# A change to a kernel

A Trainium2 kernel in Tile. Each change is traced through the code before it is run; then its result is given, and at the end why.

## The reference

~~~python
import numpy as np
def setup_inputs():
    batch, seq_len, vocab = 8, 1024, 8192
    logits = np.random.randn(batch, seq_len, vocab).astype(np.float32)
    labels = np.random.randint(0, vocab, (batch, seq_len)).astype(np.int32)
    return {
        "logits": logits,
        "labels": labels,
    }
def reference(logits: np.ndarray, labels: np.ndarray) -> np.ndarray:
    logits_max = np.max(logits, axis=-1, keepdims=True)
    exp_logits = np.exp(logits - logits_max)
    softmax = exp_logits / np.sum(exp_logits, axis=-1, keepdims=True)
    batch, seq_len, vocab = logits.shape
    one_hot = np.zeros_like(logits)
    batch_idx = np.arange(batch)[:, None]
    seq_idx = np.arange(seq_len)[None, :]
    one_hot[batch_idx, seq_idx, labels] = 1.0
    return (softmax - one_hot).astype(np.float32)
import numpy as _np_drawn
_drawn = setup_inputs
def setup_inputs():
    _np_drawn.random.seed(115843249)
    return _drawn()
~~~

## The kernel

This version passes the check below.

~~~python
from contextlib import ExitStack
import concourse.bass as bass
import concourse.tile as tile
from concourse import mybir
from concourse._compat import with_exitstack
P = 128
G = 2
SLOTS = 3
R = SLOTS * G
LAST = 4
@with_exitstack
def kernel_body(
    ctx: ExitStack,
    tc: tile.TileContext,
    logits: bass.AP,
    labels: bass.AP,
    out: bass.AP,
):
    nc = tc.nc
    fp32 = mybir.dt.float32
    i32 = mybir.dt.int32
    i16 = mybir.dt.int16
    Act = mybir.ActivationFunctionType
    Alu = mybir.AluOpType
    x_nv = logits.flatten_outer_dims()
    o_nv = out.flatten_outer_dims()
    N, V = x_nv.shape
    T = N // P
    B = T // G
    lab_bp = labels.rearrange("a b -> (a b)").rearrange("(b q) -> b q", q=G * P)
    x_b = x_nv.rearrange("(b p j) v -> b p j v", p=P, j=G)
    o_b = o_nv.rearrange("(b p j) v -> b p j v", p=P, j=G)
    const = ctx.enter_context(tc.tile_pool(name="const", bufs=1))
    psum = ctx.enter_context(tc.tile_pool(name="psum", bufs=1, space=bass.MemoryType.PSUM))
    X = const.tile([P, SLOTS, G, V], fp32)
    lab_raw = const.tile([B, G * P], labels.dtype)
    lab_f = const.tile([B, G, P], fp32)
    ident = const.tile([B, B], fp32)
    lab = const.tile([P, G, B], fp32)
    m, s, r = (const.tile([P, T], fp32, name=n) for n in ("m", "s", "r"))
    iota = psum.tile([P, V], i16)
    lab_ps = iota[:].bitcast(fp32)[:, :T].rearrange("p (j b) -> p j b", j=G)
    with tc.tile_critical():
        sem = tc.alloc_semaphore
        got = [[sem(f"got{i}{q}") for q in range(2)] for i in range(SLOTS)]
        put = [[sem(f"put{i}{q}") for q in range(2)] for i in range(SLOTS)]
        lab_got, dve, pe, pool = (sem(n) for n in ("lab_got", "dve", "pe", "pool"))
        count = {}
        def run(engine, waits, counter, method, **operands):
            for w in waits[:-1]:
                engine.wait_ge(*w)
            instruction = getattr(engine, method)(**operands)
            for w in waits[-1:]:
                instruction._wait_ge(*w)
            step = 16 if method == "dma_start" else 1
            instruction.then_inc(counter, step)
            count[counter.name] = count.get(counter.name, 0) + step
            return counter, count[counter.name]
        w_raw = run(nc.scalar, [], lab_got, "dma_start", out=lab_raw[:], in_=lab_bp)
        w = run(nc.gpsimd, [], pool, "memset", ap=ident[:], constant=0.0)
        w_ident = run(
            nc.gpsimd, [w], pool, "affine_select",
            out=ident[:], in_=ident[:], compare_op=Alu.not_equal, fill=1.0,
            base=0, pattern=[[-1, B]], channel_multiplier=1,
        )
        made = X[:, SLOTS - 1, G - 1, :].bitcast(i16)[:, :V]
        w_made = run(
            nc.gpsimd, [], pool, "iota", out=made, pattern=[[1, V]], base=0, channel_multiplier=0
        )
        step = mybir.dt.size(labels.dtype) // 4
        lab32 = lab_raw[:].bitcast(i32).rearrange("b (p j s) -> b j p s", j=G, s=step)
        w_lab = run(nc.vector, [w_raw], dve, "tensor_copy", out=lab_f[:], in_=lab32[:, :, :, 0])
        for j in range(G):
            w = run(
                nc.tensor, [w_ident, w_lab], pe, "transpose",
                out=lab_ps[:, j, :], in_=lab_f[:, j, :], identity=ident[:],
            )
        w_turned = run(nc.vector, [w], dve, "tensor_copy", out=lab[:], in_=lab_ps)
        w_iota = run(
            nc.vector, [w_turned, w_made], dve, "tensor_scalar",
            out=iota[:].bitcast(i32), in0=made.bitcast(i32), scalar1=0, scalar2=None, op0=Alu.bitwise_or,
        )
        def per_parity(name):
            return [sem(f"{name}{j}") for j in range(G)]
        max_of, exp_of, inv_of, scl_of, sub_of = map(per_parity, ("max", "exp", "inv", "scl", "sub"))
        def slot(k):
            return X[:, k // G, k % G, :]
        def column(a, k):
            return a[:, k : k + 1]
        def load(t):
            b, j = divmod(t, G)
            k = t % R
            after = [(put[k // G][q], t // R * 16) for q in range(G)] if t >= R else []
            after = after[j : j + 1] or [w_iota] * (t == R - 1)
            run(nc.sync, after, got[k // G][j], "dma_start", out=slot(k), in_=x_b[b, :, j, :])
        def row_max(k, n):
            run(
                nc.vector, [(got[k // G][k % G], n)], max_of[k % G], "tensor_reduce",
                out=column(m, k), in_=slot(k), axis=mybir.AxisListType.X, op=Alu.max, negate=True,
            )
        def row_exp(k, n):
            run(
                nc.scalar, [(max_of[k % G], n)], exp_of[k % G], "activation", out=slot(k),
                in_=slot(k), func=Act.Exp, bias=column(m, k), scale=1.0, accum_out=column(s, k),
            )
        def invert(k, n):
            run(
                nc.vector, [(exp_of[k % G], n)], inv_of[k % G], "reciprocal",
                out=column(r, k), in_=column(s, k),
            )
        def row_scale(k, n, c=slice(0, V)):
            run(
                nc.scalar, [(inv_of[k % G], n)], scl_of[k % G], "activation", out=slot(k)[:, c],
                in_=slot(k)[:, c], func=Act.Copy, bias=0.0, scale=column(r, k),
            )
        def subtract(k, n, label, c=slice(0, V)):
            run(
                nc.vector, [(scl_of[k % G], n)], sub_of[k % G], "scalar_tensor_tensor",
                out=slot(k)[:, c], in0=iota[:, c], scalar=label, in1=slot(k)[:, c],
                op0=Alu.is_equal, op1=Alu.subtract, reverse1=True,
            )
        def store(k, n, target, c=slice(0, V)):
            run(
                nc.scalar, [(sub_of[k % G], n)], put[k // G][k % G], "dma_start",
                out=target[:, c], in_=slot(k)[:, c],
            )
        def counter(engine, first):
            reg = engine.alloc_register(f"from{first}")
            engine.reg_mov(reg, first)
            return reg
        ROUNDS = T // R
        for t in range(T):
            load(t)
        row_max(0, 16)
        row_exp(0, 1)
        done = [counter(nc.vector, q + 1) for q in range(SLOTS)]
        landed = counter(nc.vector, 16)
        with nc.vector.Fori(0, ROUNDS * SLOTS, SLOTS) as b:
            for k in range(R):
                invert(k, done[k // G])
                if k == R - 1:
                    nc.vector.reg_add(landed, landed, 16)
                row_max((k + 1) % R, landed)
                subtract(k, done[k // G], lab[:, k % G, bass.ds(b + k // G, 1)])
            for reg in done:
                nc.vector.reg_add(reg, reg, SLOTS)
        done = [counter(nc.scalar, q + 1) for q in range(SLOTS)]
        with nc.scalar.Fori(0, ROUNDS * SLOTS, SLOTS) as b:
            for k in range(R):
                row_scale(k, done[k // G])
                if k == R - 1:
                    for reg in done[: SLOTS - 1]:
                        nc.scalar.reg_add(reg, reg, SLOTS)
                row_exp((k + 1) % R, done[(k + 1) % R // G])
                target = o_b[bass.ds(b + k // G, 1), :, k % G, :]
                store(k, done[k // G], target.rearrange("o p v -> (o p) v"))
            nc.scalar.reg_add(done[-1], done[-1], SLOTS)
        for t in range(ROUNDS * R, T - 1):
            k, n = t % R, t // G + 1
            invert(k, n)
            row_max(k + 1, 16 * (ROUNDS + 1))
            row_scale(k, n)
            row_exp(k + 1, n + k % G)
            subtract(k, n, lab[:, t % G, t // G : t // G + 1])
            store(k, n, o_b[t // G, :, t % G, :])
        k, n = (T - 1) % R, B
        invert(k, n)
        for q in range(4):
            c = slice(q * V // 4, (q + 1) * V // 4)
            row_scale(k, n, c)
            subtract(k, n + q, lab[:, G - 1, B - 1 : B], c)
        half = V // 2
        store(k, n + 1, o_b[B - 1, :, G - 1, :], slice(0, half))
        store(k, n + 3, o_b[B - 1, :, G - 1, :], slice(half, V))
        stored = {}
        for t in range(T):
            stored[t % R] = stored.get(t % R, 0) + 16
        stored[k] += 16
        for q in sorted(range(R), key=lambda q: (q - k - 1) % R):
            nc.scalar.wait_ge(put[q // G][q % G], stored[q])
_INS = ['logits', 'labels']
_OUTS = [((8, 1024, 8192), 'float32')]
def kernel(**inputs):
    import numpy as _np
    import concourse.bacc as _bacc
    import concourse.tile as _tile
    from concourse import mybir as _mybir
    from concourse.bass_utils import run_bass_kernel_spmd as _run
    nc = _bacc.Bacc("TRN2", target_bir_lowering=False, num_devices=1)
    arrays, args = {}, []
    for name in _INS:
        a = _np.ascontiguousarray(inputs[name])
        if a.dtype.kind in "iu":
            a = a.astype(_np.int64)
        arrays[f"in_{name}_dram"] = a
        args.append(nc.dram_tensor(f"in_{name}_dram", a.shape, _mybir.dt.from_np(a.dtype), kind="ExternalInput").ap())
    for i, (shape, dtype) in enumerate(_OUTS):
        dt = _mybir.dt.from_np(_np.dtype(dtype))
        args.append(nc.dram_tensor(f"out_{i}_dram", shape, dt, kind="ExternalOutput").ap())
    with _tile.TileContext(nc) as tc:
        kernel_body(tc, *args)
    r = _run(nc, [arrays], core_ids=[0])
    got = tuple(r.results[0][f"out_{i}_dram"] for i in range(len(_OUTS)))
    return got[0]
~~~

## The check

Each version is built for the chip and then run in the instruction-level simulator with its race detector on. The run must end, and the outputs must be finite and agree with the reference within bounds. A version can fail by a data race, a semaphore race, a deadlock, NaN or inf, wrong values, a read of memory that it has not written, or a refusal by the build. The simulator fills memory that was never written with NaN and refuses most reads of bytes that still belong to an earlier tile. Tile gives a tile its slot at its first write; tiles of one tag take their slots in the order in which the code first writes them, while other ready work may be reordered; a deadlock over slots is found when the kernel is built.

## Change 1, to the kernel above

~~~diff
--- before.py
+++ after.py
@@ -30,9 +30,12 @@
     lab_bp = labels.rearrange("a b -> (a b)").rearrange("(b q) -> b q", q=G * P)
     x_b = x_nv.rearrange("(b p j) v -> b p j v", p=P, j=G)
     o_b = o_nv.rearrange("(b p j) v -> b p j v", p=P, j=G)
+    X_at = -(-nc.sbuf_base // 32) * 32
+    ctx.enter_context(nc.sbuf_tensor("rows", [P, SLOTS, G, V], fp32))
+    X = nc.alloc_sbuf_tensor_at("X", [P, SLOTS, G, V], fp32, offset=X_at)
+    row_0 = nc.alloc_sbuf_tensor_at("X", [P, V], fp32, offset=X_at)
     const = ctx.enter_context(tc.tile_pool(name="const", bufs=1))
     psum = ctx.enter_context(tc.tile_pool(name="psum", bufs=1, space=bass.MemoryType.PSUM))
-    X = const.tile([P, SLOTS, G, V], fp32)
     lab_raw = const.tile([B, G * P], labels.dtype)
     lab_f = const.tile([B, G, P], fp32)
     ident = const.tile([B, B], fp32)
@@ -40,9 +43,12 @@
     m, s, r = (const.tile([P, T], fp32, name=n) for n in ("m", "s", "r"))
     iota = psum.tile([P, V], i16)
     lab_ps = iota[:].bitcast(fp32)[:, :T].rearrange("p (j b) -> p j b", j=G)
-    with tc.tile_critical():
-        sem = tc.alloc_semaphore
-        got = [[sem(f"got{i}{q}") for q in range(2)] for i in range(SLOTS)]
+    sem = tc.alloc_semaphore
+    got = [[sem(f"got{i}{q}") for q in range(2)] for i in range(SLOTS)]
+    first = nc.scalar.dma_start(out=row_0[:], in_=x_b[0, :, 0, :])
+    first.then_inc(got[0][0], 16)
+    tc.no_tile_sem_insts.add(first.ins.name)
+    with tc.tile_critical() as section:
         put = [[sem(f"put{i}{q}") for q in range(2)] for i in range(SLOTS)]
         lab_got, dve, pe, pool = (sem(n) for n in ("lab_got", "dve", "pe", "pool"))
         count = {}
@@ -56,7 +62,7 @@
             instruction.then_inc(counter, step)
             count[counter.name] = count.get(counter.name, 0) + step
             return counter, count[counter.name]
-        w_raw = run(nc.scalar, [], lab_got, "dma_start", out=lab_raw[:], in_=lab_bp)
+        w_raw = run(nc.sync, [], lab_got, "dma_start", out=lab_raw[:], in_=lab_bp)
         w = run(nc.gpsimd, [], pool, "memset", ap=ident[:], constant=0.0)
         w_ident = run(
             nc.gpsimd, [w], pool, "affine_select",
@@ -129,7 +135,7 @@
             engine.reg_mov(reg, first)
             return reg
         ROUNDS = T // R
-        for t in range(T):
+        for t in range(1, T):
             load(t)
         row_max(0, 16)
         row_exp(0, 1)
@@ -176,8 +182,15 @@
         for t in range(T):
             stored[t % R] = stored.get(t % R, 0) + 16
         stored[k] += 16
-        for q in sorted(range(R), key=lambda q: (q - k - 1) % R):
+        for q in sorted(range(R), key=lambda q: (q - k - 1) % R)[:-1]:
             nc.scalar.wait_ge(put[q // G][q % G], stored[q])
+    last = nc.gpsimd.alloc_register("last")
+    for step in (nc.gpsimd.reg_mov(last, stored[k]), nc.gpsimd.wait_ge(put[k // G][k % G], last)):
+        tc.add_manual_dep(
+            getattr(step, "ins", step), section.name,
+            mybir.DependencyInfo(mybir.DependencyClass.NoSync, mybir.DependencyReason.DATA),
+            reason="the last row's store ends the program",
+        )
 _INS = ['logits', 'labels']
 _OUTS = [((8, 1024, 8192), 'float32')]
 def kernel(**inputs):
~~~

### Trace

1. The hunks, in the diff's order.
- Hunk 1: `X` leaves the pool `const`. `rows` reserves `[P, SLOTS, G, V]` fp32, and `X` and `row_0` are placed by hand at `X_at`.
- Hunk 2: `sem` and the six `got` semaphores move above the critical section. `first` loads row tile 0 into `row_0` from the scalar queue, increments `got[0][0]` by 16 and is listed in `tc.no_tile_sem_insts`. The section gets the name `section`.
- Hunk 3: the label load moves from `nc.scalar` to `nc.sync`.
- Hunk 4: the load loop starts at 1.
- Hunk 5: the final scalar waits drop their last member. A `nc.gpsimd` register wait after the section takes its place, with manual dependencies.

2. Sizes. `N` = 8192, so `T` = 64, `B` = 32, `R` = 6 and `ROUNDS` = 10. `X` takes 3·2·8192·4 = 196608 bytes per partition. The pool now holds `lab_raw` 256·8 = 2048, `lab_f` 1024, `ident` 128, `lab` 256, and `m`, `s`, `r` 768 together: 4224 bytes. The sum is 200832, about 12 KiB below the roughly 208 KiB that the Trainium skill's SBUF page calls usable. Only one reservation of 192 KiB is made, since `X` and `row_0` are placed by offset. Space holds.

3. Do the hand-placed tensors lie inside the reservation? `X_at` is `nc.sbuf_base` rounded up to 32, taken before `rows` is allocated, and `rows` has the same shape as `X`. If the allocator aligns to 32 bytes, `rows` covers `X` exactly, and `const`, opened later, starts above it. The allocator's rounding is not printed; the expression is evidently written to match it. `rows` itself is never read.

4. Does `row_0` name the right bytes? `slot(0)` is `X[:, 0, 0, :]`, the first 8192 floats of each partition, at byte offset 0 of `X`. `row_0` is `[P, V]` at the same `X_at`: bytes 0 to 32767. The source `x_b[0, :, 0, :]` is what `load(0)` used, with b = 0, j = 0. Same destination, same source, legal HWDGE copy without a cast. Both handles carry the name "X"; whether the builder accepts a repeated name is not shown by the printed lines, so this stays a residual risk.

5. Is the first row's read ordered after its write? The writer is `first` with `then_inc(got[0][0], 16)`. The reader is `row_max(0, 16)`, which waits `(got[0][0], 16)`. The Trainium skill's DMA page says that only the full 16 means all data landed, and 16 is awaited. `row_exp(0, 1)` waits for `max_of[0]`, behind that reduction. Ordered without any help from Tile's tracking.

6. Does another DMA share `got[0][0]` while `first` is in flight? The next is `load(6)`: k = 0, j = 0, waiting `(put[0][0], 16)`. That store follows `sub_of[0]`, `scl_of[0]`, `inv_of[0]`, `exp_of[0]`, `max_of[0]` and so the wait for 16. No mixed completions. Counts: `load(6)` brings 32, and `load(60)` brings 11·16 = 176. The loop waits `row_max((k + 1) % R, landed)`; at k = 5 of trip 0 `landed` becomes 32 and row tile 6 is awaited. At the last trip it reaches 176, which `load(60)` supplies. The tail waits `16 * (ROUNDS + 1)` = 176 for slots 1 to 3, loaded by t = 61, 62, 63. The count is unchanged.

7. Could `first` be placed behind the section, leaving the vector engine waiting for ever? It is traced first, has no operand that anything earlier produces, and sits on the scalar queue ahead of the section's scalar instructions in program order. Nothing printed makes it unready, so a scheduler that goes by priority issues it first. Since its semaphore is incremented by hand and `no_tile_sem_insts` names it, Tile does not need to add a second update to the same DMA.

8. The label load on `nc.sync`. `w_raw` = (`lab_got`, 16) is the only increment of `lab_got`, and the vector `tensor_copy` waits on it. The sync queue issues it before `load(1)`; no wait precedes it. The removed scalar issue leaves nothing else waiting there. The source and tile are both int64, so no cast arises.

9. The load loop from 1. `load(1)` to `load(4)` have no wait. `load(5)`: k = 5, `after` is empty, so `[w_iota] * True`; it waits until `made`, which lies in slot 5, has been read by the `tensor_scalar`. `load(6)` waits 16, as above. `load(63)`: k = 3, waits `put[1][1]` for 10·16 = 160. The pool engine's `iota` writes only slot 5, and `first` writes only slot 0, so the early DMA overlaps nothing.

10. The end waits. `k` is 63 % 6 = 3; later loops use `t` and `q`, so `k` keeps 3. The sort key `(q - 4) % 6` orders 4, 5, 0, 1, 2, 3, and `[:-1]` drops exactly q = 3. `stored[3]`: t = 3, 9, …, 63 gives 11·16 = 176, plus 16 = 192. Stores on `put[1][1]`: ten dynamic trips give 160, then two halves give 32, total 192. The second half waits `n + 3` = 35 on `sub_of[1]`. Parity 1 subtracts: 31 before the last row tile, then four, 35. The value 192 is reachable and is the complete count.

11. Is the gpsimd wait put after the section or before it? The hand-off is `add_manual_dep(step, section.name, NoSync, …)`: the later-made instruction is the object and the section is the name, which reads as the step depending on the section. A placement before it would block `memset`, `affine_select` and `iota` on the same engine, so `w_ident` would never come: a deadlock. The reverse reading would need an edge against trace order, and the `reason` text says the last row's store ends the program. The edge is taken as step after section.

12. Are the register and the wait in order? `reg_mov(last, 192)` is traced first, then `wait_ge(..., last)`, both on gpsimd, and the second consumes the register. Each is tied behind the section. The wait is a sequencer instruction, but it waits on a DMA semaphore rather than signalling an engine's completion, so the trailing-nop hazard of the PSUM page does not arise. The name `step` is local inside `run`, so reuse at the outer level harms nothing.

13. Can `put[1][1]` be touched after this wait, or the output be left unfinished? No later increment exists. The other five stores' semaphores are still awaited on scalar inside the section, and the last by gpsimd before Tile's final drain and barrier. All output bytes land before the program ends.

14. Weighing. Arithmetic, counts and orders all close. What remains are builder matters: two tensors named "X", a name on `section`, a semaphore made inside the section and used after it. None is shown to be refused. The riskiest new access is the untracked write through `row_0`; `row_max(0, 16)` on `got[0][0]` closes it. The forecast is a pass, with a build refusal or a misplaced end wait as the lesser possibilities.

Verdict before the run: it passes the check (chance of passing: 77 in 100).

### Result

The version read memory that it had not written, or went out of bounds.

~~~text
RuntimeError: Attempt to read data for sbuf tensor X_55 (id: 7) accessed memory that's potentially conflicting with
  - X_56 (line 36, id: 8)
~~~

## Trying a fix

The message refuses a read through `X_55` (id 7) because its bytes potentially conflict with `X_56` (id 8), made at line 36. Line 36 is `row_0`, so `X_56` is `row_0` and `X_55` is most likely `X`. Both start at `X_at`, and `row_0` covers bytes 0 to 32767 of each partition, which are also `slot(0)`. `first` fills them through `row_0`; `row_max(0, 16)` waits for 16 on `got[0][0]` and then reads them through `X`. The wait orders the accesses but leaves the bytes with the other tensor, and the shared name "X" does not merge the two. The second allocation set this off. One tensor must serve writer and readers. Writing through `X` does that without changing `slot`, which serves every other access.

~~~diff
--- before.py
+++ after.py
@@ -34,5 +34,4 @@
     ctx.enter_context(nc.sbuf_tensor("rows", [P, SLOTS, G, V], fp32))
     X = nc.alloc_sbuf_tensor_at("X", [P, SLOTS, G, V], fp32, offset=X_at)
-    row_0 = nc.alloc_sbuf_tensor_at("X", [P, V], fp32, offset=X_at)
     const = ctx.enter_context(tc.tile_pool(name="const", bufs=1))
     psum = ctx.enter_context(tc.tile_pool(name="psum", bufs=1, space=bass.MemoryType.PSUM))
@@ -46,5 +45,5 @@
     sem = tc.alloc_semaphore
     got = [[sem(f"got{i}{q}") for q in range(2)] for i in range(SLOTS)]
-    first = nc.scalar.dma_start(out=row_0[:], in_=x_b[0, :, 0, :])
+    first = nc.scalar.dma_start(out=X[:, 0, 0, :], in_=x_b[0, :, 0, :])
     first.then_inc(got[0][0], 16)
     tc.no_tile_sem_insts.add(first.ins.name)
~~~

With `row_0` gone, `first` and `row_max(0, 16)` name the same bytes through one tensor; `rows` is never written. Addresses, space and counts stay as they were, with 16 still awaited on `got[0][0]`. The new risk is that Tile may now see the section depend on `first`, whose semaphore it does not manage, and wait for an update that never comes. The end wait on `nc.gpsimd` may also hide a fault. A pass is more likely. Chance of passing: 70 in 100.

The patched version was refused by the build.

~~~text
AssertionError: I-254: dep I-70 has no proc
  line 212, in kernel: with _tile.TileContext(nc) as tc:
~~~

### A second try, on top of the first

The patch of the first try fell short: the two tensors are gone, but its forecast risk came true. The build stops with `I-254: dep I-70 has no proc`. The printed lines do not name either number; I-70 is likely `first`, and I-254 likely the section. `first` now writes `X`, which the section reads, so Tile draws an edge from `first` to the section. `tc.no_tile_sem_insts.add(first.ins.name)` takes `first` out of Tile's semaphores, so that edge has nothing to wait on. The separate handle `row_0` had kept the edge away. One repair is a predecessor that Tile can wait for, without a second semaphore on the DMA. A small critical section around `first` supplies it; `got[0][0]` still reports the landing, and the load stays ahead of the main section.

~~~diff
--- before.py
+++ after.py
@@ -45,7 +45,7 @@
     sem = tc.alloc_semaphore
     got = [[sem(f"got{i}{q}") for q in range(2)] for i in range(SLOTS)]
-    first = nc.scalar.dma_start(out=X[:, 0, 0, :], in_=x_b[0, :, 0, :])
-    first.then_inc(got[0][0], 16)
-    tc.no_tile_sem_insts.add(first.ins.name)
+    with tc.tile_critical():
+        first = nc.scalar.dma_start(out=X[:, 0, 0, :], in_=x_b[0, :, 0, :])
+        first.then_inc(got[0][0], 16)
     with tc.tile_critical() as section:
         put = [[sem(f"put{i}{q}") for q in range(2)] for i in range(SLOTS)]
~~~

The main section should now depend on a section that Tile schedules as a unit, so the edge can be given a processor. The DMA keeps its single increment of 16 on `got[0][0]`, and `row_max(0, 16)` still waits for it; no count or space changes. The risks are how Tile signals a section that holds only a DMA, and the `nc.gpsimd` wait at the end. A pass is somewhat more likely than not. Chance of passing: 64 in 100.

The patched version passed the check.

The run confirms that one tensor for writer and reader, with `first` in its own section, satisfies the check; no chip ran it. The load moves the same bytes to the same place as in change 1, so for the first refusal the patch only quiets the check. It does not confirm what I-70 and I-254 are, or what `no_tile_sem_insts` does inside Tile: those are guesses at unprinted lines. The early load stays; its independence of the main section in Tile's eyes likely goes. "`slot`, which serves every other access" overlooks `made`, which addresses slot 5 directly.

## Why change 1 failed

The rule that decides is the check's own: most reads are refused when their bytes still belong to another tensor, even where the addresses match and a semaphore orders the accesses. Before the change, the pool tile `X` served every access and the first load stood inside the critical section, so there was neither an alias nor an edge from outside.

The second refusal follows another rule, which the build's message bears out: an instruction that something traced by Tile must wait for needs a processor in Tile's account. That `first` lost its processor through `tc.no_tile_sem_insts` is inferred: the last patch drops that listing and adds the section at once, so the run does not tell the two apart. In its own section, the load is a predecessor that the build accepts.

On a chip the bytes and the order of the changed version hold: `row_max(0, 16)` waits for the full 16 on `got[0][0]`, which the Trainium skill's DMA page says means all data landed. For this read only the checker objects.

The trace in hindsight. Step 4 went wrong. It found that `row_0` is "`[P, V]` at the same `X_at`", matched the addresses, and reduced the two handles to a question of a repeated name. The check's rule on bytes that belong to an earlier tile, set beside `out=row_0[:]` and `slot(0)`, pointed to the conflict before the run.

Step 5 correctly closed the ordering, but order does not settle whose bytes they are. Step 14 named `row_0` as the riskiest access and closed it with the same semaphore; its list of "builder matters" left out the simulator's check on reads.

Beside the placement, step 7 asked only whether Tile would add a second update to `first`. It did not ask what happens to an instruction that depends on `first`, a question that came up once `first` and the section both used `X`.

The gpsimd end wait, suspected in step 11, stands unchanged in the patched version and passed the check there.

To carry over. When a change gives two SBUF tensors overlapping bytes, check that every read names the tensor through which the bytes were last written: under this check matching addresses and a correct semaphore wait do not suffice.
